# A change to a kernel

A Trainium2 kernel in Tile for eight cores. Each change is traced through the code before it is run; then its result is given, and at the end why.

## The inputs

From the reference program:

~~~python
D_MODEL = 2048
BATCH = 1
SEQ = 256
DEPTH = 1
CHUNK = 64
Q_BLOCK = 128
CONV_WIDTH = D_MODEL // 2
ATTN_WIDTH = D_MODEL - CONV_WIDTH
CONV_KERNEL = 31
N_HEADS = 8
V_HEAD_DIM = ATTN_WIDTH // N_HEADS
QK_HEAD_DIM = V_HEAD_DIM // 2
D_FF = 5632
N_MOD = 9
IN_WIDTH = 2 * CONV_WIDTH + 3 * ATTN_WIDTH
EPS = 1e-6
NEG_INF = -1e30
kernel_name = 'hybrid_conformer_diffattn_macaron_block'
_drawn_inputs = setup_float32
def setup_float32(seed: int = 0) -> dict:
    key = jax.random.key(0)
    ks = jax.random.split(key, 26)
    f32 = jnp.float32
    D, L = D_MODEL, DEPTH
    def nrm(k, shape, std):
        return jax.random.normal(k, shape, f32) * std
    return {
        'x': nrm(ks[0], (BATCH, SEQ, D), 1.0),
        'c': nrm(ks[1], (BATCH, D), 1.0),
        'w_ada': nrm(ks[2], (L, D, N_MOD * D), 0.5 * D ** -0.5),
        'b_ada': nrm(ks[3], (L, N_MOD * D), 0.01),
        'g_pre': 1.0 + nrm(ks[4], (L, 3, D), 0.02),
        'g_post': 1.0 + nrm(ks[5], (L, 3, D), 0.02),
        'w_ffn1_gate': nrm(ks[6], (L, D, D_FF), D ** -0.5),
        'w_ffn1_up': nrm(ks[7], (L, D, D_FF), D ** -0.5),
        'w_ffn1_down': nrm(ks[8], (L, D_FF, D), D_FF ** -0.5),
        'w_in': nrm(ks[9], (L, D, IN_WIDTH), D ** -0.5),
        'b_in_conv': nrm(ks[10], (L, 2 * CONV_WIDTH), 0.02),
        'w_dw': nrm(ks[11], (L, CONV_KERNEL, CONV_WIDTH), CONV_KERNEL ** -0.5),
        'b_dw': nrm(ks[12], (L, CONV_WIDTH), 0.02),
        'conv_ln_g': 1.0 + nrm(ks[13], (L, CONV_WIDTH), 0.02),
        'conv_ln_b': nrm(ks[14], (L, CONV_WIDTH), 0.02),
        'lam_q1': nrm(ks[15], (L, QK_HEAD_DIM), 0.1),
        'lam_k1': nrm(ks[16], (L, QK_HEAD_DIM), 0.1),
        'lam_q2': nrm(ks[17], (L, QK_HEAD_DIM), 0.1),
        'lam_k2': nrm(ks[18], (L, QK_HEAD_DIM), 0.1),
        'subln_g': 1.0 + nrm(ks[19], (L, V_HEAD_DIM), 0.02),
        'w_out': nrm(ks[20], (L, CONV_WIDTH + ATTN_WIDTH, D), (CONV_WIDTH + ATTN_WIDTH) ** -0.5),
        'w_ffn2_gate': nrm(ks[21], (L, D, D_FF), D ** -0.5),
        'w_ffn2_up': nrm(ks[22], (L, D, D_FF), D ** -0.5),
        'w_ffn2_down': nrm(ks[23], (L, D_FF, D), D_FF ** -0.5),
    }
def setup_float32(seed=0):
    import zlib
    import numpy as np
    out = dict(_drawn_inputs(seed))
    spreads = {}
    factors = {'b_ada': 3.969,
     'g_pre': 6.218,
     'g_post': 7.78,
     'b_in_conv': 22.445,
     'b_dw': 8.0,
     'conv_ln_g': 36.788,
     'conv_ln_b': 37.711,
     'lam_q1': 4.996,
     'lam_k1': 6.773,
     'lam_q2': 5.318,
     'lam_k2': 8.0,
     'subln_g': 34.344}
    for name, (base, spread) in spreads.items():
        noise = np.random.default_rng([zlib.crc32(name.encode()), seed]).standard_normal(out[name].shape)
        drawn = base * np.exp(spread * noise) if base else spread * noise
        out[name] = __import__('jax').numpy.asarray(drawn.astype(out[name].dtype))
    for name, factor in factors.items():
        out[name] = (out[name] * factor).astype(out[name].dtype)
    return out
def setup_inputs():
    return {k: jnp.asarray(v).astype(jnp.bfloat16) for k, v in setup_float32(0).items()}
~~~

## The kernel

This version passes the check below. Lines that stand in the diff are not repeated here, as marked.

~~~python
import numpy as np
import concourse.bass as bass
import concourse.tile as tile
from concourse import mybir
from concourse.masks import make_identity
BF = mybir.dt.bfloat16
F16 = mybir.dt.float16
F32 = mybir.dt.float32
I32 = mybir.dt.int32
AF = mybir.ActivationFunctionType
ALU = mybir.AluOpType
AX = mybir.AxisListType
GROUPS = [list(range(8))]
ALL8 = ("core_a", "core_b", "hbm")
D = 2048
KT = 16
SEQ = 256
# ... lines 18 to 27 stand in the diff
        "w_ada": (None, ALL8, None),
        "w_ffn1_gate": (None, None, ALL8),
        "w_ffn1_up": (None, None, ALL8),
        "w_ffn1_down": (None, ALL8, None),
        "w_ffn2_gate": (None, None, ALL8),
        "w_ffn2_up": (None, None, ALL8),
        "w_ffn2_down": (None, ALL8, None),
        "w_dw": (None, None, ALL8),
        "b_dw": (None, ALL8),
        "conv_ln_g": (None, ALL8),
        "conv_ln_b": (None, ALL8),
    }
def kernel(tc: tile.TileContext, ins: dict, outs: list) -> None:
    nc = tc.nc
    out = outs[0]
    pid = nc.partition_id()
    import contextlib
    with contextlib.ExitStack() as es:
        es.enter_context(nc.allow_low_precision("bf16 operands"))
        es.enter_context(nc.allow_non_contiguous_dma(reason="small vectors"))
        cp = es.enter_context(tc.sbuf_pool(name="const", bufs=1))
        wgu = es.enter_context(tc.sbuf_pool(name="wgu", bufs=16))
        wdp = es.enter_context(tc.sbuf_pool(name="wdp", bufs=6))
# ... lines 51 to 65 stand in the diff
        make_identity(nc, ident[:])
        ident16 = cp.tile([128, 128], F16, name="ident16")
        nc.vector.tensor_copy(ident16[:], ident[:])
# ... lines 69 to 89 stand in the diff
        stB = cp.tile([128, 128], BF, name="stB")
        nc.scalar.dma_start(out=stB[:], in_=ins["b_ada"][0, 0:16384].rearrange("(k p) -> k p", p=128))
        stC = cp.tile([64, 128], BF, name="stC")
        nc.scalar.dma_start(out=stC[0:16, :], in_=ins["b_ada"][0, 16384:18432].rearrange("(k p) -> k p", p=128))
        nc.scalar.dma_start(out=stC[16:47, :], in_=ins["w_dw"][0])
        nc.scalar.dma_start(out=stC[47:48, :], in_=ins["b_dw"][:, :])
        nc.scalar.dma_start(out=stC[48:49, :], in_=ins["conv_ln_g"][:, :])
        nc.scalar.dma_start(out=stC[49:50, :], in_=ins["conv_ln_b"][:, :])
        nc.scalar.dma_start(out=stC[50:51, :], in_=ins["subln_g"][:, :])
        nc.scalar.dma_start(out=stC[51:52, :], in_=ins["b_in_conv"][:, bass.ds(pid * 128, 128)])
        nc.scalar.dma_start(out=stC[52:53, :], in_=ins["b_in_conv"][:, bass.ds(pid * 128 + 1024, 128)])
        lamt = cp.tile([1, 4, 64], BF, name="lamt")
        for i, n in enumerate(("lam_q1", "lam_k1", "lam_q2", "lam_k2")):
            nc.scalar.dma_start(out=lamt[:, i, :], in_=ins[n][:, :])
        slopes = np.repeat((2.0 ** -(np.arange(8, dtype=np.float32) + 1.0))[:, None], 128, axis=1).astype(np.float32)
        slope_d = nc.inline_tensor(slopes, name="slopes")
        slope = cp.tile([128, 1], F32, name="slope")
        nc.sync.dma_start(out=slope[:], in_=slope_d[bass.ds(pid, 1), :].rearrange("o p -> p o"))
        ones_d = cp.tile([128, 128], BF, name="ones_d")
        nc.vector.memset(ones_d[:], 1.0 / D)
        ones_v = cp.tile([128, 128], BF, name="ones_v")
        nc.vector.memset(ones_v[:], 1.0 / 128.0)
        ones_f = cp.tile([128, 128], F32, name="ones_f")
        nc.vector.memset(ones_f[:], 1.0)
        ones_c = cp.tile([128, 128], F32, name="ones_c")
        nc.vector.memset(ones_c[:], 1.0 / 1024.0)
        ps = trps()
        nc.tensor.transpose(ps[:, 0:2], stc[:, :], ident[0:2, 0:2])
        cT = cp.tile([128, 2, 2], BF, name="cT")
        cth = cp.tile([128, 2], F32, name="cth")
        nc.scalar.activation(cth[:], ps[:, 0:2], AF.Tanh, scale=0.5)
        nc.vector.tensor_scalar(cth[:], cth[:], 0.5, 0.5, ALU.mult, ALU.add)
        nc.vector.tensor_mul(cth[:], cth[:], ps[:, 0:2])
        nc.vector.tensor_copy(cT[:, :, 0], cth[:])
        nc.vector.tensor_sub(cT[:, :, 1], cth[:], cT[:, :, 0])
        gpp = cp.tile([128, 96], F32, name="gpp")
        ps = trps()
        nc.tensor.transpose(ps[:, 0:96], stA[:, :], ident[0:96, 0:96])
        nc.vector.tensor_copy(gpp[:], ps[:, 0:96])
        bada = cp.tile([128, 144], F32, name="bada")
        ps = trps()
        nc.tensor.transpose(ps[:, 0:128], stB[:, :], ident[:, :])
        nc.vector.tensor_copy(bada[:, 0:128], ps[:, 0:128])
        svec = cp.tile([128, 53], F32, name="svec")
        ps = trps()
        nc.tensor.transpose(ps[:, 0:53], stC[0:53, :], ident[0:53, 0:53])
        nc.vector.tensor_copy(svec[:], ps[:, 0:53])
        nc.vector.tensor_copy(bada[:, 128:144], svec[:, 0:16])
        v_wdw, v_bdw, v_lng, v_lnb = svec[:, 16:47], svec[:, 47:48], svec[:, 48:49], svec[:, 49:50]
        v_bina, v_bing = svec[:, 51:52], svec[:, 52:53]
        v_sub = cp.tile([128, 1], F32, name="v_sub")
        nc.vector.tensor_scalar(v_sub[:], svec[:, 50:51], 1.0 - LAM_INIT, None, ALU.mult)
# ... lines 142 to 149 stand in the diff
        nc.vector.tensor_reduce(ls[:], lp[:], AX.X, ALU.add)
        nc.scalar.activation(ls[:], ls[:], AF.Exp)
        lam1 = cp.tile([1, 1], F32, name="lam1")
        nc.vector.tensor_sub(lam1[:], ls[:, 0:1], ls[:, 1:2])
        nc.vector.tensor_scalar(lam1[:], lam1[:], LAM_INIT, None, ALU.add)
        ps = stps()
        nc.tensor.matmul(ps[:, 0:1], lhsT=ones_f[0:1, :], rhs=lam1[:], start=True, stop=True)
        neglam = cp.tile([128, 1], F32, name="neglam")
        nc.vector.tensor_scalar(neglam[:], ps[:, 0:1], -1.0, None, ALU.mult)
        biasm = cp.tile([128, 2, 256], F32, name="biasm")
        nc.gpsimd.iota(biasm[:], pattern=[[128, 2], [-1, 256]], base=0, channel_multiplier=1,
                       allow_small_or_imprecise_dtypes=True)
        nc.scalar.activation(biasm[:], biasm[:], AF.Abs)
        nslope = cp.tile([128, 1], F32, name="nslope")
        nc.vector.tensor_scalar(nslope[:], slope[:], -1.0, None, ALU.mult)
        nc.vector.tensor_scalar(biasm[:], biasm[:], nslope[:, 0:1], None, ALU.mult)
        nc.vector.memset(biasm[0:64, 0, 64:256], NEG)
        nc.vector.memset(biasm[0:64, 1, 192:256], NEG)
        def rstd_of(ms, n, name):
            xe = wk.tile([128, n], F32, name=f"nx_{name}")
            nc.vector.tensor_scalar(xe[:], ms, EPS, None, ALU.add)
            ti = wk.tile([128, n], I32, name=f"ni_{name}")
            nc.vector.tensor_scalar(ti[:], xe[:].bitcast(I32), 1, None, ALU.arith_shift_right)
            y = wk.tile([128, n], F32, name=f"ny_{name}")
            nc.vector.tensor_scalar(y[:].bitcast(I32), ti[:], -1.0, float(0x5F3759DF), ALU.mult, ALU.add)
            t = wk.tile([128, n], F32, name=f"nt_{name}")
            for _ in range(2):
                nc.vector.tensor_mul(t[:], y[:], y[:])
                nc.vector.scalar_tensor_tensor(t[:], t[:], -0.5, xe[:], ALU.mult, ALU.mult)
                nc.vector.scalar_tensor_tensor(y[:], t[:], 1.5, y[:], ALU.add, ALU.mult)
            return y
        mod = {}
        def ada_batch(ids, stream):
            n = len(ids)
            part = cp.tile([128, n * 16], F32, name=f"adap{ids[0]}")
            rec = cp.tile([128, 8, n * 16], F32, name=f"adar{ids[0]}")
            ps = stps()
            for a, i in enumerate(ids):
                w = ada_w[i]
                for m in range(16):
                    for j in range(2):
                        nc.tensor.matmul(ps[:, (a * 16 + m) * 2:(a * 16 + m) * 2 + 2], lhsT=w[:, j, m * 128:(m + 1) * 128],
                                         rhs=cT[:, j, :], start=j == 0, stop=j == 1)
            nc.vector.tensor_reduce(part[:], ps[:, 0:n * 32].rearrange("p (f u) -> p f u", u=2), AX.X, ALU.add)
            with tc.collective(replica_groups=GROUPS, shared_outs=[rec[:]], sems=1, stream=stream) as cc:
                (s,) = cc.sems
                inc = cc.remote_dma_broadcast_einops(rec[:], part[:], remote_sem=s, repeat="R p f -> S p R f")
                cc.wait_inc(s, inc, acquire=[rec[:]])
            res = cp.tile([128, n * 16], F32, name=f"adas{ids[0]}")
            nc.vector.tensor_reduce(res[:], rec[:].rearrange("p r f -> p f r"), AX.X, ALU.add)
            for a, i in enumerate(ids):
                m = cp.tile([128, 16], F32, name=f"mod{i}")
                nc.vector.tensor_add(m[:], res[:, a * 16:(a + 1) * 16], bada[:, i * 16:(i + 1) * 16])
                mod[i] = m
        def scale_vec(i, l):
            t = cp.tile([128, 16], F32, name=f"A{l}")
            nc.vector.scalar_tensor_tensor(t[:], mod[i][:], 1.0, gpp[:, l * 16:(l + 1) * 16], ALU.add, ALU.mult)
            return t
        def gate_vec(i, l, f):
# ... lines 209 to 251 stand in the diff
            res = []
# ... lines 253 to 311 stand in the diff
        def bk(v):
            return v[:].unsqueeze(1).to_broadcast([128, KT, TO])
        def mean_sq(src_sq):
            ps = stps()
            for kt in range(KT):
                nc.tensor.matmul(ps[:, 0:TO], lhsT=ones_d[:], rhs=src_sq[:, kt, :], start=kt == 0, stop=kt == KT - 1)
# ... lines 318 to 417 stand in the diff
            for m in range(2):
                nc.scalar.activation(s[:, m, 0:nk], s[:, m, 0:nk], AF.Exp, bias=nmx[:, m:m + 1], accum_out=sm[:, m:m + 1])
            rs = wk2.tile([128, 2], F32, name="rs")
            nc.vector.reciprocal(rs[:], sm[:])
            nc.vector.tensor_mul(rs[:, 1:2], rs[:, 1:2], neglam[:])
# ... lines 423 to 487 stand in the diff
~~~

## The check

Each version is built for the chip and then run in the instruction-level simulator with its race detector on. The run must end, and the outputs must be finite and agree with the reference within bounds. A version can fail by a data race, a semaphore race, a deadlock, NaN or inf, wrong values, a read of memory that it has not written, or a refusal by the build. The simulator fills memory that was never written with NaN and refuses most reads of bytes that still belong to an earlier tile. Tile gives a tile its slot at its first write; tiles of one tag take their slots in the order in which the code first writes them, while other ready work may be reordered; a deadlock over slots is found when the kernel is built.

## Change 1, to the kernel above

~~~diff
--- before.py
+++ after.py
@@ -18,10 +18,11 @@
 FF = 704
 EPS = 1e-6
 NEG = -1e30
-NH = 1
+NH = 2
 TG = SEQ // NH
 TO = TG // 8
 LAM_INIT = 0.8 - 0.6
+LOOKAHEAD = 4
 def input_shard_spec():
     return {
         "c": (None, ALL8),
@@ -51,15 +52,22 @@
         wap = es.enter_context(tc.sbuf_pool(name="wap", bufs=3))
         wk = es.enter_context(tc.sbuf_pool(name="work", bufs=1))
         wk2 = es.enter_context(tc.sbuf_pool(name="work2", bufs=2))
-        pmm = es.enter_context(tc.psum_pool(name="pmm", bufs=4))
+        pmm = es.enter_context(tc.psum_pool(name="pmm", bufs=6))
         pst = es.enter_context(tc.psum_pool(name="pst", bufs=2))
-        ptr = es.enter_context(tc.psum_pool(name="ptr", bufs=2))
         def mmps():
             return pmm.tile([128, 512], F32, name="mm")
         def stps():
             return pst.tile([128, 512], F32, name="st")
         def trps(dt=BF):
-            return ptr.tile([128, 1024], dt, name="tr")
+            return pst.tile([128, 1024], dt, name="tr", tag="st")
+        loads = []
+        def load(dst, src):
+            i = nc.sync.dma_start(out=dst, in_=src)
+            if len(loads) >= LOOKAHEAD:
+                tc.add_manual_dep(i.ins, loads[-LOOKAHEAD].ins.name,
+                                  mybir.DependencyInfo(mybir.DependencyClass.Sync, mybir.DependencyReason.DATA),
+                                  reason="bounded DMA queue")
+            loads.append(i)
         stc = cp.tile([2, 128], BF, name="stc")
         nc.sync.dma_start(out=stc[:], in_=ins["c"][0].rearrange("(j p) -> j p", p=128))
         ident = cp.tile([128, 128], BF, name="ident")
@@ -69,21 +77,19 @@
         nc.scalar.preload_act_table_set("exp_and_others")
         big = cp.tile([128, 8 * D], BF, name="big", tag="big")
         xs = [big[:, i * D:(i + 1) * D] for i in range(2)]
+        for i in range(2):
+            load(xs[i], ins["x"][0, i * 128:(i + 1) * 128, :])
         ada_w = {}
         def load_ada(i):
             t = wap.tile([128, 2, D], BF, name="ada")
-            nc.sync.dma_start(
-                out=t[:],
-                in_=ins["w_ada"][0, :, i * D:(i + 1) * D].rearrange("(j p) f -> p j f", p=128),
-            )
+            for j in range(2):
+                load(t[:, j, :], ins["w_ada"][0, j * 128:(j + 1) * 128, i * D:(i + 1) * D])
             ada_w[i] = t
         load_ada(1)
         load_ada(0)
-        for i in range(2):
-            nc.sync.dma_start(out=xs[i], in_=ins["x"][0, i * 128:(i + 1) * 128, :])
-        xown = big[0:NH * TO, 6 * D:7 * D]
-        for g in range(NH):
-            nc.scalar.dma_start(out=xown[g * TO:(g + 1) * TO, :], in_=ins["x"][0, bass.ds(pid * TO + g * TG, TO), :])
+        xown = big[0:TO, 6 * D:8 * D].rearrange("t (g f) -> t g f", g=NH)
+        for g in range(NH):
+            nc.scalar.dma_start(out=xown[:, g, :], in_=ins["x"][0, bass.ds(pid * TO + g * TG, TO), :])
         stA = cp.tile([96, 128], BF, name="stA")
         nc.scalar.dma_start(out=stA[0:48, :], in_=ins["g_pre"][0].rearrange("l (k p) -> (l k) p", p=128))
         nc.scalar.dma_start(out=stA[48:96, :], in_=ins["g_post"][0].rearrange("l (k p) -> (l k) p", p=128))
@@ -142,8 +148,6 @@
         v_bingh = cp.tile([128, 1], F32, name="v_bingh")
         nc.vector.tensor_scalar(v_bingh[:], v_bing, 0.5, None, ALU.mult)
         diag = cp.tile([128, 31, 128], BF, name="diag")
-        for k in range(31):
-            nc.gpsimd.tensor_scalar(diag[:, k, :], ident[:], v_wdw[:, k:k + 1], None, ALU.mult)
         lp = cp.tile([1, 2, 64], F32, name="lp")
         nc.vector.tensor_mul(lp[:], lamt[:, 0:4:2, :], lamt[:, 1:4:2, :])
         ls = cp.tile([1, 2], F32, name="ls")
@@ -209,43 +213,40 @@
             t = cp.tile([128, 16], F32, name=f"G{l}")
             nc.vector.scalar_tensor_tensor(t[:], mod[i][:], f, gpp[:, 48 + l * 16:48 + (l + 1) * 16], ALU.mult, ALU.mult)
             return t
-        ada_batch([0, 1], "ada")
-        A1 = scale_vec(1, 0)
-        S1 = mod[0]
         xnT = big[:, 2 * D:4 * D].bitcast(F16).rearrange("p (k t) -> p k t", k=KT)
         for i in range(2):
-            junk = wk.tile([128, D], BF, name="junk")
+            junk = wk.tile([128, D], BF, name="junk", tag=f"rr{i}")
             ss = wk2.tile([128, 1], F32, name="ss")
             nc.scalar.activation(junk[:], xs[i], AF.Square, accum_out=ss[:])
             nc.vector.tensor_scalar(ss[:], ss[:], 1.0 / D, None, ALU.mult)
             r = rstd_of(ss[:], 1, "x")
-            xn = wk.tile([128, D], F16, name="xn", tag="junk")
+            xn = wk.tile([128, D], F16, name="xn", tag=f"rr{i}")
             nc.vector.tensor_scalar(xn[:], xs[i], r[:, 0:1], None, ALU.mult)
             for q in range(2):
-                ps = trps(F16)
+                ps = pmm.tile([128, 1024], F16, name="trx", tag="mm")
                 for k in range(8):
                     kt = q * 8 + k
                     nc.tensor.transpose(ps[:, k * 128:(k + 1) * 128], xn[:, kt * 128:(kt + 1) * 128], ident16[:])
-                nc.any.tensor_copy(xnT[:, q * 8:(q + 1) * 8, i * 128:(i + 1) * 128],
-                                   ps[:].rearrange("p (k t) -> p k t", k=8))
+                dst = xnT[:, q * 8:(q + 1) * 8, i * 128:(i + 1) * 128]
+                if q:
+                    nc.scalar.copy(dst, ps[:].rearrange("p (k t) -> p k t", k=8))
+                else:
+                    nc.vector.tensor_copy(dst, ps[:].rearrange("p (k t) -> p k t", k=8))
+        ada_batch([1, 0], "ada")
+        A1 = scale_vec(1, 0)
+        S1 = mod[0]
         h1 = big[:, 4 * D:6 * D].bitcast(F16).rearrange("p (k t) -> p k t", k=KT)
         for kt in range(KT):
-            nc.vector.tensor_scalar(h1[:, kt, :], xnT[:, kt, :], A1[:, kt:kt + 1], S1[:, kt:kt + 1], ALU.mult, ALU.add)
-        xres = []
-        for g in range(NH):
-            xr = cp.tile([128, KT, TO], F32, name=f"xr{g}")
-            ps = trps()
-            for kt in range(KT):
-                nc.tensor.transpose(ps[:, kt * TO:(kt + 1) * TO], xown[g * TO:(g + 1) * TO, kt * 128:(kt + 1) * 128],
-                                    ident[g * TO:(g + 1) * TO, g * TO:(g + 1) * TO])
-            nc.vector.tensor_copy(xr[:], ps[:, 0:KT * TO].rearrange("p (k t) -> p k t", t=TO))
-            xres.append(xr)
+            if kt % 3 == 1:
+                nc.scalar.activation(h1[:, kt, :], xnT[:, kt, :], AF.Identity, bias=S1[:, kt:kt + 1], scale=A1[:, kt:kt + 1])
+            else:
+                nc.vector.tensor_scalar(h1[:, kt, :], xnT[:, kt, :], A1[:, kt:kt + 1], S1[:, kt:kt + 1], ALU.mult, ALU.add)
         def load_gu(l):
             res = []
             for kt in range(KT):
                 t = wgu.tile([128, 2, FF], BF, name="gu")
                 for a, n in enumerate(("gate", "up")):
-                    nc.sync.dma_start(out=t[:, a, :], in_=ins[f"w_ffn{l}_{n}"][0, kt * 128:(kt + 1) * 128, :])
+                    load(t[:, a, :], ins[f"w_ffn{l}_{n}"][0, kt * 128:(kt + 1) * 128, :])
                 res.append(t)
             return res
         def load_d(l):
@@ -253,59 +254,65 @@
             for i in range(6):
                 t = wdp.tile([128, D], BF, name="wd")
                 n = 128 if i < 5 else 64
-                nc.sync.dma_start(out=t[0:n, :], in_=ins[f"w_ffn{l}_down"][0, i * 128:i * 128 + n, :])
+                load(t[0:n, :], ins[f"w_ffn{l}_down"][0, i * 128:i * 128 + n, :])
                 res.append(t)
             return res
-        def ffn(wg, wd, h, g, tag):
-            at = wk.tile([128, 6, TG], BF, name="at")
+        def gu_tiles():
+            return [mmps() for _ in range(3)]
+        def gu_step(wg, pts, h, g, kt):
+            rhs = h(kt, g)
             for i in range(5):
-                pg, pu = mmps(), mmps()
-                for a, p in ((0, pg), (1, pu)):
-                    for kt in range(KT):
-                        nc.tensor.matmul(p[:, 0:TG], lhsT=wg[kt][:, a, i * 128:(i + 1) * 128], rhs=h(kt, g),
-                                         start=kt == 0, stop=kt == KT - 1)
-                th = wk2.tile([128, TG], F32, name="th")
-                nc.scalar.activation(th[:], pg[:, 0:TG], AF.Tanh, scale=0.5)
-                nc.vector.scalar_tensor_tensor(th[:], th[:], 1.0, pg[:, 0:TG], ALU.add, ALU.mult)
-                nc.vector.tensor_mul(at[:, i, :], th[:], pu[:, 0:TG])
-            p1 = mmps()
-            for kt in range(KT):
                 for a in range(2):
-                    nc.tensor.matmul(p1[64 * a:64 * a + 64, 0:TG], lhsT=wg[kt][:, a, 640:704], rhs=h(kt, g),
-                                     start=kt == 0, stop=kt == KT - 1)
-            th = wk2.tile([128, TG], F32, name="th")
-            nc.scalar.activation(th[0:64, :], p1[0:64, 0:TG], AF.Tanh, scale=0.5)
-            nc.vector.scalar_tensor_tensor(th[0:64, :], th[0:64, :], 1.0, p1[0:64, 0:TG], ALU.add, ALU.mult)
-            nc.vector.tensor_mul(at[0:64, 5, :], th[0:64, :], p1[64:128, 0:TG])
+                    c = (i % 2) * 256 + a * 128
+                    nc.tensor.matmul(pts[i // 2][:, c:c + 128], lhsT=wg[kt][:, a, i * 128:(i + 1) * 128], rhs=rhs,
+                                     start=kt == 0 and c == 0, stop=kt == KT - 1, skip_group_check=True)
+            for a in range(2):
+                nc.tensor.matmul(pts[2][64 * a:64 * a + 64, 256:384], lhsT=wg[kt][:, a, 640:704], rhs=rhs,
+                                 start=False, stop=kt == KT - 1, skip_group_check=True)
+        def swiglu(pts, g):
+            at = wk.tile([128, 6, TG], BF, name=f"at{g}")
+            for b in range(3):
+                n = 2 if b < 2 else 1
+                v = pts[b][:].rearrange("p (i a t) -> p i a t", i=2, a=2)
+                th = wk2.tile([128, 2, TG], F32, name="th")
+                nc.scalar.activation(th[:, 0:n, :], v[:, 0:n, 0, :], AF.Tanh, scale=0.5)
+                nc.vector.scalar_tensor_tensor(th[:, 0:n, :], th[:, 0:n, :], 1.0, v[:, 0:n, 0, :], ALU.add, ALU.mult)
+                nc.vector.tensor_mul(at[:, 2 * b:2 * b + n, :], th[:, 0:n, :], v[:, 0:n, 1, :])
+            th = wk2.tile([128, 2, TG], F32, name="th")
+            nc.scalar.activation(th[0:64, 0, :], pts[2][0:64, 256:384], AF.Tanh, scale=0.5)
+            nc.vector.scalar_tensor_tensor(th[0:64, 0, :], th[0:64, 0, :], 1.0, pts[2][0:64, 256:384], ALU.add, ALU.mult)
+            nc.vector.tensor_mul(at[0:64, 5, :], th[0:64, 0, :], pts[2][64:128, 256:384])
+            return at
+        def down(wd, at):
             def contract(ps, m):
                 for i in range(6):
                     n = 128 if i < 5 else 64
                     nc.tensor.matmul(ps, lhsT=wd[i][0:n, m * 128:(m + 1) * 128], rhs=at[0:n, i, :],
                                      start=i == 0, stop=i == 5)
             return contract
-        def reduce_scatter(contract, scale, tag):
+        def scatter(contract, scale, g):
+            rec = wk.tile([128, 4, 8, 4 * TO], BF, name=f"rr{g}")
+            with tc.collective(replica_groups=GROUPS, shared_outs=[rec[:]], sems=4, stream=f"rs{g}") as cc:
+                for c in range(4):
+                    snd = wk2.tile([128, 8, 4, TO], BF, name="snd")
+                    ps = mmps()
+                    for mm in range(4):
+                        contract(ps[:, mm * 128:(mm + 1) * 128], c * 4 + mm)
+                    src = ps[:].rearrange("p (m s t) -> p s m t", m=4, s=8)
+                    if c % 2:
+                        nc.scalar.activation(snd[:], src, AF.Copy, scale=scale)
+                    else:
+                        nc.vector.tensor_scalar(snd[:], src, scale, None, ALU.mult)
+                    inc = cc.remote_dma_broadcast_einops(rec[:, c], snd[:].rearrange("p s m t -> p s (m t)"),
+                                                         remote_sem=cc.sems[c], rearrange="R p S f -> S p R f")
+                    cc.wait_inc(cc.sems[c], inc, acquire=[rec[:, c]])
+            return rec
+        def reduce(rec):
             yps = stps()
-            recs = [wk.tile([128, 8, 4 * TO], BF, name=f"rr{c}", tag=f"rr{c}") for c in range(4)]
-            with tc.collective(replica_groups=GROUPS, shared_outs=[r[:] for r in recs], sems=4, stream="rs" + tag) as cc:
-                sends = []
-                for c in range(4):
-                    snd = wk.tile([128, 8, 4, TO], BF, name=f"snd{c}")
-                    for mm in range(4):
-                        m = c * 4 + mm
-                        ps = mmps()
-                        contract(ps[:, 0:TG], m)
-                        src = ps[:, 0:TG].rearrange("p (s t) -> p s t", t=TO)
-                        if mm % 2:
-                            nc.scalar.activation(snd[:, :, mm, :], src, AF.Copy, scale=scale)
-                        else:
-                            nc.vector.tensor_scalar(snd[:, :, mm, :], src, scale, None, ALU.mult)
-                    inc = cc.remote_dma_broadcast_einops(recs[c][:], snd[:].rearrange("p s m t -> p s (m t)"),
-                                                         remote_sem=cc.sems[c], rearrange="R p S f -> S p R f")
-                    cc.wait_inc(cc.sems[c], inc, acquire=[recs[c][:]])
-                for c in range(4):
-                    for r in range(8):
-                        nc.tensor.matmul(yps[:, c * 4 * TO:(c + 1) * 4 * TO], lhsT=ident[:], rhs=recs[c][:, r, :],
-                                         start=r == 0, stop=r == 7)
+            for c in range(4):
+                for r in range(8):
+                    nc.tensor.matmul(yps[:, c * 4 * TO:(c + 1) * 4 * TO], lhsT=ident[:], rhs=rec[:, c, r, :],
+                                     start=r == 0, stop=r == 7)
             return yps
         def bt(v):
             return v[:].unsqueeze(2).to_broadcast([128, KT, TO])
@@ -318,100 +325,125 @@
             return rstd_of(ps[:, 0:TO], TO, "t")
         def residual(yps, g, G):
             y3 = yps[:, 0:KT * TO].rearrange("p (k t) -> p k t", t=TO)
-            sq = wk.tile([128, KT, TO], BF, name="sq")
+            sq = wk2.tile([128, KT, TO], BF, name="sq")
             nc.scalar.activation(sq[:], y3, AF.Square)
-            t1 = wk.tile([128, KT, TO], F32, name="t1")
+            t1 = wk2.tile([128, KT, TO], F32, name="t1")
             nc.vector.tensor_mul(t1[:], y3, bt(G))
             r = mean_sq(sq)
             nc.vector.tensor_mul(t1[:], t1[:], bk(r))
             nc.vector.tensor_add(xres[g][:], xres[g][:], t1[:])
-        def next_h(g, A, S, tag):
+        def next_h(g, A, S):
             xr = xres[g]
-            sq = wk.tile([128, KT, TO], BF, name="sq")
+            sq = wk2.tile([128, KT, TO], BF, name="sq")
             nc.scalar.activation(sq[:], xr[:], AF.Square)
-            t1 = wk.tile([128, KT, TO], F32, name="t1")
+            t1 = wk2.tile([128, KT, TO], F32, name="t1")
             nc.vector.tensor_mul(t1[:], xr[:], bt(A))
             r = mean_sq(sq)
             nc.vector.tensor_mul(t1[:], t1[:], bk(r))
-            hs = wk.tile([128, KT, TO], F16, name="hs")
+            hs = wk2.tile([128, KT, TO], F16, name="hs")
             nc.vector.tensor_add(hs[:], t1[:], bt(S))
-            hr = [wk.tile([128, 8, 4, TO], F16, name=f"hr{c}", tag=f"rr{c}") for c in range(4)]
-            with tc.collective(replica_groups=GROUPS, shared_outs=[t[:] for t in hr], sems=4, stream="ag" + tag) as cc:
-                for c in range(4):
+            hr = wk.tile([128, 2, 8, 8 * TO], F16, name=f"hr{g}")
+            with tc.collective(replica_groups=GROUPS, shared_outs=[hr[:]], sems=2, stream=f"ag{g}") as cc:
+                for c in range(2):
                     inc = cc.remote_dma_broadcast_einops(
-                        hr[c][:].rearrange("p r k t -> p r (k t)"),
-                        hs[:, c * 4:(c + 1) * 4, :].rearrange("p k t -> p (k t)"),
+                        hr[:, c], hs[:, c * 8:(c + 1) * 8, :].rearrange("p k t -> p (k t)"),
                         remote_sem=cc.sems[c], repeat="R p f -> S p R f")
-                    cc.wait_inc(cc.sems[c], inc, acquire=[hr[c][:]])
-            return lambda kt, g_: hr[kt // 4][:, :, kt % 4, :]
+                    cc.wait_inc(cc.sems[c], inc, acquire=[hr[:, c]])
+            v = hr[:].rearrange("p c r (k t) -> p c k r t", t=TO)
+            return lambda kt: v[:, kt // 8, kt % 8]
+        LAG = 4
         wg1 = load_gu(1)
         wd1 = load_d(1)
         for i in (2, 4, 3):
             load_ada(i)
-        con = ffn(wg1, wd1, lambda kt, g: h1[:, kt, g * TG:(g + 1) * TG], 0, "f1")
-        yps = reduce_scatter(con, 0.5, "a")
+        hh = lambda kt, g: h1[:, kt, g * TG:(g + 1) * TG]
+        pts = [gu_tiles(), gu_tiles()]
+        for kt in range(KT + LAG):
+            if kt < KT:
+                gu_step(wg1, pts[0], hh, 0, kt)
+            if kt >= LAG:
+                gu_step(wg1, pts[1], hh, 1, kt - LAG)
+        xres = []
+        for g in range(NH):
+            xr = cp.tile([128, KT, TO], F32, name=f"xr{g}")
+            ps = trps()
+            for kt in range(KT):
+                nc.tensor.transpose(ps[:, kt * TO:(kt + 1) * TO], xown[:, g, kt * 128:(kt + 1) * 128], ident[0:TO, 0:TO])
+            nc.vector.tensor_copy(xr[:], ps[:, 0:KT * TO].rearrange("p (k t) -> p k t", t=TO))
+            xres.append(xr)
+        recs = []
+        for g in range(NH):
+            recs.append(scatter(down(wd1, swiglu(pts[g], g)), 0.5, g))
         ada_batch([2, 3, 4], "ada")
         G1, A2, S2 = gate_vec(2, 0, 0.5), scale_vec(4, 1), mod[3]
+        for k in range(31):
+            nc.vector.tensor_scalar(diag[:, k, :], ident[:], v_wdw[:, k:k + 1], None, ALU.mult)
         w_in = cp.tile([128, KT, 640], BF, name="w_in", tag="big")
-        for b in range(5):
-            nc.sync.dma_start(out=w_in[:, :, b * 128:(b + 1) * 128],
-                              in_=ins["w_in"][0, :, bass.ds(pid * 128 + b * 1024, 128)].rearrange("(k p) c -> p k c", p=128))
+        for b in (1, 0, 2, 3, 4):
+            for q in range(2):
+                load(w_in[:, q * 8:(q + 1) * 8, b * 128:(b + 1) * 128],
+                     ins["w_in"][0, q * 1024:(q + 1) * 1024, bass.ds(pid * 128 + b * 1024, 128)].rearrange("(k p) c -> p k c", p=128))
         w_o = cp.tile([128, 2, D], BF, name="w_o")
         for b in range(2):
-            nc.sync.dma_start(out=w_o[:, b, :], in_=ins["w_out"][0, bass.ds(pid * 128 + b * 1024, 128), :])
+            load(w_o[:, b, :], ins["w_out"][0, bass.ds(pid * 128 + b * 1024, 128), :])
         for i in (5, 7, 6):
             load_ada(i)
-        residual(yps, 0, G1)
-        h2 = next_h(0, A2, S2, "a")
-        def proj(b):
-            p = mmps()
-            for kt in range(KT):
-                nc.tensor.matmul(p[:, 0:TG], lhsT=w_in[:, kt, b * 128:(b + 1) * 128], rhs=h2(kt, 0),
-                                 start=kt == 0, stop=kt == KT - 1)
-            return p
-        pa, pg = proj(0), proj(1)
-        th = wk2.tile([128, SEQ], F32, name="th")
-        nc.scalar.activation(th[:], pg[:, 0:SEQ], AF.Tanh, bias=v_bingh[:, 0:1], scale=0.5)
-        av = wk.tile([128, SEQ], F32, name="av")
-        nc.vector.tensor_scalar(av[:], pa[:, 0:SEQ], v_bina, 0.5, ALU.add, ALU.mult)
+        h2 = []
+        for g in range(NH):
+            residual(reduce(recs[g]), g, G1)
+            h2.append(next_h(g, A2, S2))
         vpad = cp.tile([128, 30 + SEQ], BF, name="vpad")
         nc.vector.memset(vpad[:, 0:30], 0.0)
-        nc.vector.scalar_tensor_tensor(vpad[:, 30:], th[:], 1.0, av[:], ALU.add, ALU.mult)
-        qkv = []
-        for b, n in ((2, "q"), (3, "k"), (4, "v")):
-            p = proj(b)
-            t = cp.tile([128, SEQ], BF if n == "v" else F16, name=n + "T")
-            nc.any.tensor_copy(t[:], p[:, 0:SEQ])
-            qkv.append(t)
-        qT, kT, vT = qkv
-        pc = mmps()
-        for k in range(31):
-            nc.tensor.matmul(pc[:, 0:SEQ], lhsT=diag[:, k, :], rhs=vpad[:, k:k + SEQ], start=k == 0, stop=k == 30)
-        cv = wk.tile([128, 2, SEQ], F32, name="cv", tag="t1")
-        nc.vector.tensor_scalar(cv[:, 0, :], pc[:, 0:SEQ], v_bdw, None, ALU.add)
-        nc.scalar.activation(cv[:, 1, :], pc[:, 0:SEQ], AF.Square, bias=v_bdw)
-        ps = stps()
-        nc.tensor.matmul(ps[0:1, 0:512], lhsT=ones_c[:, 0:1], rhs=cv[:].rearrange("p a t -> p (a t)"), start=True, stop=True)
-        lst = wk.tile([1, 512], F32, name="lst", tag="junk")
-        nc.scalar.copy(lst[:], ps[0:1, :])
-        lsr = cp.tile([8, 512], F32, name="lsr")
-        with tc.collective(replica_groups=GROUPS, shared_outs=[lsr[:]], sems=1, stream="ln") as cc:
-            inc = cc.remote_dma_broadcast_einops(lsr[:], lst[:], remote_sem=cc.sems[0], repeat="R p f -> S (R p) f")
-            cc.wait_inc(cc.sems[0], inc, acquire=[lsr[:]])
+        qT = cp.tile([128, SEQ], F16, name="qT")
+        kT = cp.tile([128, SEQ], F16, name="kT")
+        vT = cp.tile([128, SEQ], BF, name="vT")
         v_tok = cp.tile([128, 2, 128], BF, name="v_tok")
-        ps = trps()
-        for b in range(2):
-            nc.tensor.transpose(ps[:, b * 128:(b + 1) * 128], vT[:, b * 128:(b + 1) * 128], ident[:])
-        nc.vector.tensor_copy(v_tok[:], ps[:, 0:256].rearrange("p (b e) -> p b e", b=2))
-        po = mmps()
-        for qb in range(2):
-            nk = 128 * (qb + 1)
-            s = wk.tile([128, 2, 256], F32, name="s")
+        def proj(ps, b, g):
+            for kt in range(KT):
+                nc.tensor.matmul(ps, lhsT=w_in[:, kt, b * 128:(b + 1) * 128], rhs=h2[g](kt), start=kt == 0, stop=kt == KT - 1)
+        def conv_front(g):
+            tok = slice(g * TG, (g + 1) * TG)
+            ps = mmps()
+            proj(ps[:, 0:128], 1, g)
+            proj(ps[:, 128:256], 0, g)
+            th = wk2.tile([128, 2, TG], F32, name="th")
+            nc.scalar.activation(th[:, 0, :], ps[:, 0:128], AF.Tanh, bias=v_bingh[:, 0:1], scale=0.5)
+            nc.vector.tensor_scalar(th[:, 1, :], ps[:, 128:256], v_bina, 0.5, ALU.add, ALU.mult)
+            nc.vector.scalar_tensor_tensor(vpad[:, 30 + g * TG:30 + (g + 1) * TG], th[:, 0, :], 1.0, th[:, 1, :], ALU.add, ALU.mult)
+            pc = mmps()
+            for k in range(31):
+                nc.tensor.matmul(pc[:, 0:TG], lhsT=diag[:, k, :], rhs=vpad[:, k + g * TG:k + (g + 1) * TG], start=k == 0, stop=k == 30)
+            cv = wk.tile([128, 2, TG], F32, name=f"cv{g}")
+            nc.vector.tensor_scalar(cv[:, 0, :], pc[:, 0:TG], v_bdw, None, ALU.add)
+            nc.scalar.activation(cv[:, 1, :], pc[:, 0:TG], AF.Square, bias=v_bdw)
+            ps = stps()
+            nc.tensor.matmul(ps[0:1, 0:256], lhsT=ones_c[:, 0:1], rhs=cv[:].rearrange("p a t -> p (a t)"), start=True, stop=True)
+            lst = wk.tile([1, 256], F32, name=f"lst{g}")
+            nc.scalar.copy(lst[:], ps[0:1, 0:256])
+            lsr = wk.tile([8, 256], F32, name=f"lsr{g}")
+            with tc.collective(replica_groups=GROUPS, shared_outs=[lsr[:]], sems=1, stream=f"ln{g}") as cc:
+                inc = cc.remote_dma_broadcast_einops(lsr[:], lst[:], remote_sem=cc.sems[0], repeat="R p f -> S (R p) f")
+                cc.wait_inc(cc.sems[0], inc, acquire=[lsr[:]])
+            return cv, lsr
+        def attention(g):
+            tok = slice(g * TG, (g + 1) * TG)
+            nk = TG * (g + 1)
+            ps = mmps()
+            proj(ps[:, 0:128], 2, g)
+            proj(ps[:, 128:256], 3, g)
+            nc.scalar.copy(qT[:, tok], ps[:, 0:128])
+            nc.vector.tensor_copy(kT[:, tok], ps[:, 128:256])
+            ps = mmps()
+            proj(ps[:, 0:128], 4, g)
+            nc.scalar.copy(vT[:, tok], ps[:, 0:128])
+            s = wk2.tile([128, 2, 256], F32, name="s")
             for m in range(2):
                 sp = mmps()
-                nc.tensor.matmul(sp[:, 0:nk], lhsT=qT[64 * m:64 * m + 64, qb * 128:(qb + 1) * 128],
-                                 rhs=kT[64 * m:64 * m + 64, 0:nk], start=True, stop=True)
-                nc.vector.scalar_tensor_tensor(s[:, m, 0:nk], sp[:, 0:nk], 0.125, biasm[:, qb, 0:nk], ALU.mult, ALU.add)
+                nc.tensor.matmul(sp[:, 0:nk], lhsT=qT[64 * m:64 * m + 64, tok], rhs=kT[64 * m:64 * m + 64, 0:nk], start=True, stop=True)
+                nc.vector.scalar_tensor_tensor(s[:, m, 0:nk], sp[:, 0:nk], 0.125, biasm[:, g, 0:nk], ALU.mult, ALU.add)
+            pt = trps()
+            nc.tensor.transpose(pt[:, 0:128], vT[:, tok], ident[:])
+            nc.scalar.copy(v_tok[:, g, :], pt[:, 0:128])
             nmx = wk2.tile([128, 2], F32, name="nmx")
             nc.vector.tensor_reduce(nmx[:], s[:, :, 0:nk], AX.X, ALU.max, negate=True)
             sm = wk2.tile([128, 2], F32, name="sm")
@@ -423,65 +455,83 @@
             nc.vector.tensor_scalar(s[:, 1, 0:nk], s[:, 1, 0:nk], rs[:, 1:2], None, ALU.mult)
             ab = wk2.tile([128, 256], BF, name="ab")
             nc.vector.scalar_tensor_tensor(ab[:, 0:nk], s[:, 0, 0:nk], rs[:, 0:1], s[:, 1, 0:nk], ALU.mult, ALU.add)
-            ps = trps()
-            for kb in range(qb + 1):
-                nc.tensor.transpose(ps[:, kb * 128:(kb + 1) * 128], ab[:, kb * 128:(kb + 1) * 128], ident[:])
+            pt = trps()
+            for kb in range(g + 1):
+                nc.tensor.transpose(pt[:, kb * 128:(kb + 1) * 128], ab[:, kb * 128:(kb + 1) * 128], ident[:])
             aT = wk2.tile([128, 256], BF, name="aT")
-            nc.scalar.copy(aT[:, 0:nk], ps[:, 0:nk])
-            for kb in range(qb + 1):
-                nc.tensor.matmul(po[:, qb * 128:(qb + 1) * 128], lhsT=v_tok[:, kb, :], rhs=aT[:, kb * 128:(kb + 1) * 128],
-                                 start=kb == 0, stop=kb == qb)
-        sqo = wk.tile([128, SEQ], BF, name="sqo")
-        nc.scalar.activation(sqo[:], po[:, 0:SEQ], AF.Square)
-        ps = stps()
-        nc.tensor.matmul(ps[:, 0:SEQ], lhsT=ones_v[:], rhs=sqo[:], start=True, stop=True)
-        r = rstd_of(ps[:, 0:SEQ], SEQ, "o")
-        yat = cp.tile([128, SEQ], BF, name="yat")
-        nc.vector.scalar_tensor_tensor(yat[:], po[:, 0:SEQ], v_sub[:, 0:1], r[:], ALU.mult, ALU.mult)
-        ps = stps()
-        nc.tensor.matmul(ps[:, :], lhsT=ones_f[0:8, :], rhs=lsr[:], start=True, stop=True)
-        mean = wk.tile([128, SEQ], F32, name="mean")
-        nc.vector.tensor_copy(mean[:], ps[:, 0:SEQ])
-        msq = wk.tile([128, SEQ], F32, name="msq")
-        nc.vector.tensor_mul(msq[:], mean[:], mean[:])
-        nc.vector.tensor_sub(msq[:], ps[:, SEQ:512], msq[:])
-        nc.vector.tensor_scalar(msq[:], msq[:], 0.0, None, ALU.max)
-        r = rstd_of(msq[:], SEQ, "o")
-        cn = wk.tile([128, SEQ], F32, name="cn")
-        nc.vector.tensor_sub(cn[:], cv[:, 0, :], mean[:])
-        nc.vector.tensor_mul(cn[:], cn[:], r[:])
-        nc.vector.tensor_scalar(cn[:], cn[:], v_lng, v_lnb, ALU.mult, ALU.add)
-        th = wk2.tile([128, SEQ], F32, name="th")
-        nc.scalar.activation(th[:], cn[:], AF.Tanh, scale=0.5)
-        nc.vector.tensor_scalar(cn[:], cn[:], 0.5, None, ALU.mult)
-        ycv = cp.tile([128, SEQ], BF, name="ycv")
-        nc.vector.scalar_tensor_tensor(ycv[:], th[:], 1.0, cn[:], ALU.add, ALU.mult)
-        def con_o(ps, m):
-            nc.tensor.matmul(ps, lhsT=w_o[:, 1, m * 128:(m + 1) * 128], rhs=yat[:], start=True, stop=False)
-            nc.tensor.matmul(ps, lhsT=w_o[:, 0, m * 128:(m + 1) * 128], rhs=ycv[:], start=False, stop=True)
-        yps = reduce_scatter(con_o, 1.0, "a")
+            nc.scalar.copy(aT[:, 0:nk], pt[:, 0:nk])
+            po = mmps()
+            for kb in range(g + 1):
+                nc.tensor.matmul(po[:, 0:128], lhsT=v_tok[:, kb, :], rhs=aT[:, kb * 128:(kb + 1) * 128], start=kb == 0, stop=kb == g)
+            sqo = wk2.tile([128, TG], BF, name="sqo")
+            nc.scalar.activation(sqo[:], po[:, 0:128], AF.Square)
+            ps = stps()
+            nc.tensor.matmul(ps[:, 0:TG], lhsT=ones_v[:], rhs=sqo[:], start=True, stop=True)
+            r = rstd_of(ps[:, 0:TG], TG, "o")
+            yat = wk.tile([128, TG], BF, name=f"yat{g}")
+            nc.vector.scalar_tensor_tensor(yat[:], po[:, 0:128], v_sub[:, 0:1], r[:], ALU.mult, ALU.mult)
+            return yat
+        def conv_back(cv, lsr, g):
+            ps = stps()
+            nc.tensor.matmul(ps[:, 0:256], lhsT=ones_f[0:8, :], rhs=lsr[:], start=True, stop=True)
+            mean = wk.tile([128, TG], F32, name="mean")
+            nc.vector.tensor_copy(mean[:], ps[:, 0:TG])
+            msq = wk.tile([128, TG], F32, name="msq")
+            nc.vector.tensor_mul(msq[:], mean[:], mean[:])
+            nc.vector.tensor_sub(msq[:], ps[:, TG:256], msq[:])
+            nc.vector.tensor_scalar(msq[:], msq[:], 0.0, None, ALU.max)
+            r = rstd_of(msq[:], TG, "o")
+            cn = wk.tile([128, TG], F32, name="cn")
+            nc.vector.tensor_sub(cn[:], cv[:, 0, :], mean[:])
+            nc.vector.tensor_mul(cn[:], cn[:], r[:])
+            nc.vector.tensor_scalar(cn[:], cn[:], v_lng, v_lnb, ALU.mult, ALU.add)
+            th = wk2.tile([128, 2, TG], F32, name="th")
+            nc.scalar.activation(th[:, 0, :], cn[:], AF.Tanh, scale=0.5)
+            nc.vector.tensor_scalar(cn[:], cn[:], 0.5, None, ALU.mult)
+            ycv = wk.tile([128, TG], BF, name=f"ycv{g}")
+            nc.vector.scalar_tensor_tensor(ycv[:], th[:, 0, :], 1.0, cn[:], ALU.add, ALU.mult)
+            return ycv
+        recs = []
+        for g in range(NH):
+            cv, lsr = conv_front(g)
+            yat = attention(g)
+            ycv = conv_back(cv, lsr, g)
+            def con_o(ps, m, yat=yat, ycv=ycv):
+                nc.tensor.matmul(ps, lhsT=w_o[:, 1, m * 128:(m + 1) * 128], rhs=yat[:], start=True, stop=False)
+                nc.tensor.matmul(ps, lhsT=w_o[:, 0, m * 128:(m + 1) * 128], rhs=ycv[:], start=False, stop=True)
+            recs.append(scatter(con_o, 1.0, g))
         ada_batch([5, 6, 7], "ada")
         G2, A3, S3 = gate_vec(5, 1, 1.0), scale_vec(7, 2), mod[6]
         wg2 = load_gu(2)
+        load_ada(8)
         wd2 = load_d(2)
-        load_ada(8)
-        residual(yps, 0, G2)
-        h3 = next_h(0, A3, S3, "a")
-        con = ffn(wg2, wd2, h3, 0, "f2")
-        yps = reduce_scatter(con, 0.5, "a")
+        h3 = []
+        for g in range(NH):
+            residual(reduce(recs[g]), g, G2)
+            h3.append(next_h(g, A3, S3))
+        frs = cp.tile([128, NH, D], BF, name="frs", tag="big")
+        ats = []
+        for g in range(NH):
+            pt = gu_tiles()
+            for kt in range(KT):
+                gu_step(wg2, pt, lambda kt, g: h3[g](kt), g, kt)
+            ats.append(swiglu(pt, g))
         ada_batch([8], "ada")
         G3 = gate_vec(8, 2, 0.5)
-        residual(yps, 0, G3)
-        xf = wk.tile([128, KT, TO], BF, name="hs")
-        nc.vector.tensor_copy(xf[:], xres[0][:])
-        fo = wk.tile([TO, D], BF, name="fo", tag="junk")
-        for q in range(2):
+        for g in range(NH):
+            rec = scatter(down(wd2, ats[g]), 0.5, g)
+            residual(reduce(rec), g, G3)
+            xf = wk2.tile([128, KT, TO], BF, name="xf")
+            nc.vector.tensor_copy(xf[:], xres[g][:])
             ps = trps()
-            for k in range(8):
-                nc.tensor.transpose(ps[0:TO, k * 128:(k + 1) * 128], xf[:, q * 8 + k, :], ident[:])
-            nc.any.tensor_copy(fo[:, q * 1024:(q + 1) * 1024], ps[0:TO, :])
-        fr = cp.tile([TO, 8, D], BF, name="fr", tag="big")
-        with tc.collective(replica_groups=GROUPS, shared_outs=[fr[:]], sems=1, stream="out") as cc:
-            inc = cc.remote_dma_broadcast_einops(fr[:], fo[:], remote_sem=cc.sems[0], repeat="R p f -> S p R f")
-            cc.wait_inc(cc.sems[0], inc, acquire=[fr[:]])
-        nc.sync.dma_start(out=out[0].rearrange("(r p) f -> p r f", p=TO), in_=fr[:])
+            for q in range(2):
+                nc.tensor.transpose(ps[:, q * 128:(q + 1) * 128], xf[:, q * 8:(q + 1) * 8, :].rearrange("p k t -> p (k t)"), ident[:])
+            fo = wk2.tile([128, 2, 128], BF, name="fo")
+            nc.vector.tensor_copy(fo[:], ps[:, 0:256].rearrange("p (h d) -> p h d", h=2))
+            fr = frs[:, g, :]
+            with tc.collective(replica_groups=GROUPS, shared_outs=[fr], sems=2, stream=f"out{g}") as cc:
+                for q in range(2):
+                    inc = cc.remote_dma_broadcast_einops(fr[:, q * 1024:(q + 1) * 1024], fo[:, q, :], remote_sem=cc.sems[q],
+                                                         repeat="R (k t) d -> S (R t) (k d)", sizes=dict(k=8, t=TO))
+                    cc.wait_inc(cc.sems[q], inc, acquire=[fr[:, q * 1024:(q + 1) * 1024]])
+            nc.sync.dma_start(out=out[0, g * TG:(g + 1) * TG, :], in_=fr)
~~~

### Trace

1. Hunks in order.
- `NH = 2`: TG 128, TO 16; `LOOKAHEAD`.
- Pools: `pmm` 6 banks, `ptr` dropped, `trps` shares tag "st" in `pst`; `load` adds an edge to the fourth earlier load.
- x loads come first, `load_ada` is split in two, and `xown` becomes [16, 2, D].
- `diag` fill moves to Vector, later.
- x path: tags `rr{i}`, transposes in "mm" banks, `ada_batch([1, 0])`, h1 partly on Scalar.
- FFN: `gu_tiles`/`gu_step`/`swiglu`/`down`; `scatter` and `reduce` per g.
- `residual`/`next_h` use `wk2`; `hr{g}` has 2 semaphores.
- Body: LAG interleave, late `xres`, split `w_in` loads.
- Mixer per g: `conv_front`, `attention`, `conv_back`.
- FFN2 and output per g, through `frs` and stream `out{g}`.

2. PSUM space. `pmm` takes 6 banks and `pst` 2, which is all 8. The tile shapes are [128,512] F32, [128,1024] BF and [128,1024] F16, each 2 KiB, so one bank each.

3. SBUF, in bytes per partition, since the sum is close to the limit.
- `const`: big 32768, diag 7936, w_o 8192; six 256-byte staging and identity tiles 1536; lamt 512, lp 512; ones 1536; gpp, bada, svec 1184; biasm 2048; ada tiles 1280+1920+1920+640 = 5760; nine mods 576; six A/G 384; xr 2048; vpad 576; qT, kT, vT 1536; v_tok 512; nine small ones 288. Sum 67904.
- Weights: 45056 + 24576 + 24576 = 94208.
- `work`: rr 8192, at 3072, hr 8192, cv 2048, lst and lsr 4096, rstd sets 128+256+2048, yat and ycv 1024, mean, msq, cn 1536. Sum 30592.
- `work2`: th 1024, snd 1024, sq 512, t1 1024, hs 512, s 2048, ab 512, aT 512, sqo 256, xf 512, fo 512, four small 128 = 8576, doubled 17152.
- Total 209856 against about 212992 (208 KiB). It fits by about 3 KiB.

4. Does `start=kt == 0 and c == 0` lose a partial sum? At kt=0, i=0, a=0 the matmul into pts[0][:, 0:128] starts: it clears the bank's bits on all four quadrants. The write at c=128 has start False and finds clear bits, so it overwrites; so do c=256 and c=384 for i=1. Tile 1 repeats this with i=2, 3. In tile 2, i=4, a=0 starts; then columns 256:384 are written by partitions 0:64 and 64:128, still with clear bits there. The Trainium skill's PSUM page gives exactly this idiom: one first matmul per bank and quadrant, with the other groups on disjoint columns. Bits set per quadrant do not mix, because the two halves lie in quadrants 0–1 and 2–3. At kt=7 and kt=15 everything accumulates. The start matmul needs the gate half and c=128 the up half, on different loads, but both write one bank of one tile, where the same-bank dependency keeps TensorE queue order. Interleaving g=0 with g=1 touches other banks.

5. Is anything unwritten read in tile 2? `v[:, 0:n, ...]` with n=1 takes columns 0:256, and the tail takes 256:384. Columns 384:512 are not read. Each two-input Vector instruction has one PSUM operand only.

6. Slots of "mm". The four x transposes release theirs through copies. pts[0] takes three at kt=0 and pts[1] three at step 4, so six are held. `scatter` for g=0 needs a seventh. `swiglu(pts[0], 0)` precedes it and depends only on PE work already written, so three come free. g=1 follows likewise. In FFN2 each g takes three and `swiglu` ends their use.

7. Slots of "st". `reduce` holds `yps` while `mean_sq` takes the second slot. `yps` is last read by `tensor_mul(t1[:], y3, bt(G))`, and `mean_sq` ends in the rstd read. The attention transposes, statistics and LN sums each have a reader directly after them. No third simultaneous holder appears.

8. Can the load chain cycle? Loads 0..5 are x0, x1 and the four ada halves; load 4 waits for load 0. Slot waits: ada4 needs ada1 or ada0 consumed by `ada_batch([1, 0])`; w_in needs big's readers, including the late `xown` transposes; ada5 needs batch [2,3,4]; gu2 needs gu1's matmuls; ada8 needs batch [5,6,7]. In each case the consumer is fed by loads earlier in the chain: batch [2,3,4] precedes w_in's loads, and batch [5,6,7] does not use gu2. The argument direction of `add_manual_dep` reads naturally as the new load after the old one.

9. Scatter and reduce shapes. `contract` runs four complete groups sequentially in one bank; a later start clears bits but not finished data. `src` is [128, 8, 4, 16], equal to `snd`. `rec[:, c]` is [128, 8, 64], matching (m t) = 64. `snd` has two slots for four sends: c=2 waits for send 0 to finish reading, which depends on nothing after c=2. `reduce` writes column c*64 + m*16 + t, which is kt*16 + t.

10. Tags `rr{i}`. junk, xn and rec are each 4096 bytes with one slot. junk has no later reader, xn ends with its transposes, and rec for the mixer follows `reduce` of FFN1. hr0 for h3 waits on `proj` reads of h2, whose loops all precede it. Remote readiness comes through `shared_outs`.

11. `next_h` returns `v[:, kt // 8, kt % 8]`, [128, 8, 16], token order r*16 + t; `xown` rows come from pid*16 + g*128. These agree. Each closure binds its own `hr`, and `con_o` binds yat and ycv as defaults.

12. Moved producers. `diag` is filled before `conv_front`. `xres` is built before `residual`. S1 and A1 precede h1, and Identity with per-partition scale and bias is legal on ScalarE. Is vpad complete for g=0? Taps read k..k+127, at most column 157; columns 0:30 are zeroed and 30:158 written. For g=1, columns 128..285 are read, and 158:286 is just written. `attention(0)` uses nk=128, and `attention(1)` uses 256 with kT and v_tok halves both written.

13. Output. The transpose of xf's (k t) block gives partition k*16+t, column d. The broadcast maps `"R (k t) d -> S (R t) (k d)"` into fr[R*16+t, k*128+d], with kt = q*8+k: the right positions. The source partition is split as k, t, while the destination has only t on partitions. The Trainium skill's DMA page warns that a non-leading dimension stepping whole partitions mis-addresses. One DMA could not carry this, but eight per-k pieces can. How the helper divides it is not printed, so no failure can be charged. `frs` reuses big after w_in's readers, and the out DMA follows both `wait_inc` calls over its columns.

14. Weighing. No certain fault is found. Space is close but fits; the bank-sharing starts are sound; slots and the load chain have no cycle. The riskiest new access is the partition-regrouping output broadcast, whose index mapping closes with `sizes=dict(k=8, t=TO)` but whose lowering is unseen. Next is the shared-bank accumulation, closed by `start=kt == 0 and c == 0`. The forecast is a pass.

Verdict before the run: it passes the check (chance of passing: 73 in 100).

### Result

The version passed the check.

## Why change 1 passed

A near version was refused by the build:

~~~text
ValueError: Not enough space for pool "work2" with 24.75 kb per partition, max_allocated=0 in MemoryType.SB. There was 15.65625 kb per partition left
Pool allocated at kernel.py:60
~~~

From that version to this one:

~~~diff
--- before.py
+++ after.py
@@ -216,10 +216,10 @@
         xnT = big[:, 2 * D:4 * D].bitcast(F16).rearrange("p (k t) -> p k t", k=KT)
         for i in range(2):
-            junk = wk.tile([128, D], BF, name="junk")
+            junk = wk.tile([128, D], BF, name="junk", tag=f"rr{i}")
             ss = wk2.tile([128, 1], F32, name="ss")
             nc.scalar.activation(junk[:], xs[i], AF.Square, accum_out=ss[:])
             nc.vector.tensor_scalar(ss[:], ss[:], 1.0 / D, None, ALU.mult)
             r = rstd_of(ss[:], 1, "x")
-            xn = wk.tile([128, D], F16, name="xn", tag="junk")
+            xn = wk.tile([128, D], F16, name="xn", tag=f"rr{i}")
             nc.vector.tensor_scalar(xn[:], xs[i], r[:, 0:1], None, ALU.mult)
             for q in range(2):
@@ -510,4 +510,5 @@
             residual(reduce(recs[g]), g, G2)
             h3.append(next_h(g, A3, S3))
+        frs = cp.tile([128, NH, D], BF, name="frs", tag="big")
         ats = []
         for g in range(NH):
@@ -528,9 +529,9 @@
             fo = wk2.tile([128, 2, 128], BF, name="fo")
             nc.vector.tensor_copy(fo[:], ps[:, 0:256].rearrange("p (h d) -> p h d", h=2))
-            fr = wk2.tile([128, D], BF, name="fr")
-            with tc.collective(replica_groups=GROUPS, shared_outs=[fr[:]], sems=2, stream=f"out{g}") as cc:
+            fr = frs[:, g, :]
+            with tc.collective(replica_groups=GROUPS, shared_outs=[fr], sems=2, stream=f"out{g}") as cc:
                 for q in range(2):
                     inc = cc.remote_dma_broadcast_einops(fr[:, q * 1024:(q + 1) * 1024], fo[:, q, :], remote_sem=cc.sems[q],
                                                          repeat="R (k t) d -> S (R t) (k d)", sizes=dict(k=8, t=TO))
                     cc.wait_inc(cc.sems[q], inc, acquire=[fr[:, q * 1024:(q + 1) * 1024]])
-            nc.sync.dma_start(out=out[0, g * TG:(g + 1) * TG, :], in_=fr[:])
+            nc.sync.dma_start(out=out[0, g * TG:(g + 1) * TG, :], in_=fr)
~~~

The tightest place is SBUF space. The rule comes from the message: a pool must fit in the bytes per partition that earlier pools leave.

The near version asked 24.75 KiB for `work2` with 15.65625 left, 9.09375 short. Two of its choices cost the difference. `fr = wk2.tile([128, D], BF, name="fr")` takes 4 KiB in each of two slots, 8 KiB. Its `junk` tag, shared by `junk` and `xn`, adds 4 KiB to `work`.

Here `tag=f"rr{i}"` puts both tiles into slots that `rec` already needs at 4096 bytes. `frs = cp.tile([128, NH, D], BF, name="frs", tag="big")` needs 8 KiB inside the 32 KiB `big` slot. By subtraction `work2` asks 16.75 KiB with 19.65625 left, so 2.90625 KiB remain. Each saving alone would still be short: by 1.09375 KiB with `frs` only, by 5.09375 KiB with `rr{i}` only (not run).

The reuse holds because `junk` has no reader, `xn` is last read by its transposes before `scatter` fills `rec`, and the last readers of `w_in` are the `proj` matmuls, written before `frs`.

The trace in hindsight. The forecast was right. Step 3 decided it: its 17152 bytes for `work2` are exactly the 16.75 KiB that the message implies once 8 KiB of `fr` is taken off, and its "about 3 KiB" of room agrees with 2.90625. Steps 10 and 13 named why the `rr{i}` and `big` slots may be reused.

Step 8's reading of the argument order of `add_manual_dep` and step 13's "eight per-k pieces" were guesses about unseen code. The pass settles that this load chain builds without a deadlock and that the broadcast gives right values in the simulator; it leaves open how that broadcast is lowered and what a chip does with it.

To carry over. When a change splits work into halves and doubles tiles, total each pool as bytes per tag times slots, and for each tile moved into another tag's slot check that the earlier tile's last reader is written before the new tile's first write.
